# A change to a kernel

A Trainium2 kernel in raw Bass. Each change is traced through the code before it is run; then its result is given, and at the end why.

## The inputs

From the reference program:

~~~python
D_MODEL = 1024
BATCH = 1
SEQ = 1024
DEPTH = 1
CHUNK = 64
D_MIX = D_MODEL
RWKV_HEADS = 8
RWKV_HEAD_DIM = 64
RWKV_WIDTH = RWKV_HEADS * RWKV_HEAD_DIM
DECAY_RANK = 64
A_RANK = 64
GATE_RANK = 128
GN_EPS = 64e-5
ATTN_HEADS = 8
ATTN_HEAD_DIM = 64
ATTN_WIDTH = ATTN_HEADS * ATTN_HEAD_DIM
IDX_HEADS = 8
IDX_DIM = 64
MAX_TOPK = 256
Q_BLOCK = 64
REL_BUCKETS = 32
REL_MAX_DISTANCE = 128
D_FF = 4 * D_MODEL
PLE_DIM = 256
NORM_EPS = 1e-6
LN_EPS = 1e-6
NEG_INF = -1e30
RWKV_SPLITS = (RWKV_WIDTH, DECAY_RANK, RWKV_WIDTH, RWKV_WIDTH, A_RANK, GATE_RANK)
RWKV_COLS = sum(RWKV_SPLITS)
DSA_SPLITS = (ATTN_WIDTH, ATTN_WIDTH, ATTN_WIDTH, IDX_HEADS * IDX_DIM, IDX_DIM, IDX_HEADS)
DSA_COLS = sum(DSA_SPLITS)
IN_COLS = RWKV_COLS + DSA_COLS
kernel_name = 'hybrid_rwkv7_dsa_stream_block'
_drawn_inputs = setup_inputs
def setup_inputs(seed: int = 0) -> dict:
    key = jax.random.key(seed)
    ks = iter(jax.random.split(key, 32))
    nrm = lambda shape, s: jax.random.normal(next(ks), shape, jnp.float32) * s
    gain = lambda shape: 1.0 + nrm(shape, 0.05)
    H, N = RWKV_HEADS, RWKV_HEAD_DIM
    return {
        'x': nrm((BATCH, SEQ, D_MODEL), 1.0),
        'p': nrm((DEPTH, BATCH, SEQ, PLE_DIM), 1.0),
        'w_in': nrm((DEPTH, D_MODEL, IN_COLS), D_MODEL ** -0.5),
        'shift_mu': jax.random.uniform(next(ks), (DEPTH, RWKV_COLS), jnp.float32),
        'rwkv_w0': nrm((DEPTH, RWKV_WIDTH), 1.0) - 1.0,
        'rwkv_w2': nrm((DEPTH, DECAY_RANK, RWKV_WIDTH), 0.5 * DECAY_RANK ** -0.5),
        'rwkv_a0': nrm((DEPTH, RWKV_WIDTH), 0.1),
        'rwkv_a2': nrm((DEPTH, A_RANK, RWKV_WIDTH), 0.5 * A_RANK ** -0.5),
        'rwkv_g2': nrm((DEPTH, GATE_RANK, RWKV_WIDTH), GATE_RANK ** -0.5),
        'rwkv_k_k': 0.85 + nrm((DEPTH, RWKV_WIDTH), 0.05),
        'rwkv_k_a': 1.0 + nrm((DEPTH, RWKV_WIDTH), 0.05),
        'rwkv_r_k': nrm((DEPTH, H, N), 0.1),
        'rwkv_ln_g': gain((DEPTH, RWKV_WIDTH)),
        'rwkv_ln_b': nrm((DEPTH, RWKV_WIDTH), 0.02),
        'idx_k_ln_g': gain((DEPTH, IDX_DIM)),
        'idx_k_ln_b': nrm((DEPTH, IDX_DIM), 0.02),
        'rel_bias': nrm((REL_BUCKETS, ATTN_HEADS), 0.5),
        'w_out': nrm((DEPTH, D_MIX, D_MODEL), D_MIX ** -0.5),
        'w_ffn1': nrm((DEPTH, D_MODEL, D_FF), D_MODEL ** -0.5),
        'w_ffn2': nrm((DEPTH, D_FF, D_MODEL), D_FF ** -0.5),
        'w_ple': nrm((DEPTH, PLE_DIM, D_MODEL), PLE_DIM ** -0.5),
        'w_ple_gate': nrm((DEPTH, D_MODEL, D_MODEL), D_MODEL ** -0.5),
        'norm_mix_pre': gain((DEPTH, D_MODEL)),
        'norm_mix_post': gain((DEPTH, D_MODEL)),
        'norm_ffn_pre': gain((DEPTH, D_MODEL)),
        'norm_ffn_post': gain((DEPTH, D_MODEL)),
        'norm_ple_pre': gain((DEPTH, D_MODEL)),
        'norm_ple_post': gain((DEPTH, D_MODEL)),
    }
def setup_inputs(seed=0):
    import zlib
    import numpy as np
    out = dict(_drawn_inputs(seed))
    spreads = {}
    factors = {'rwkv_k_k': 19.687,
     'rwkv_ln_b': 4.167,
     'idx_k_ln_g': 2.935,
     'idx_k_ln_b': 19.26,
     'norm_ple_pre': 5.697}
    for name, (base, spread) in spreads.items():
        noise = np.random.default_rng([zlib.crc32(name.encode()), seed]).standard_normal(out[name].shape)
        drawn = base * np.exp(spread * noise) if base else spread * noise
        out[name] = __import__('jax').numpy.asarray(drawn.astype(out[name].dtype))
    for name, factor in factors.items():
        out[name] = (out[name] * factor).astype(out[name].dtype)
    return out
~~~

## The kernel

This version passes the check below. Parts that the changes do not touch are left out, as marked.

~~~python
from contextlib import ExitStack
import numpy as np
import concourse.bass as bass
from concourse import mybir
from concourse.alu_op_type import AluOpType as ALU
F32 = mybir.dt.float32
F32R = mybir.dt.float32r
U32 = mybir.dt.uint32
I32 = mybir.dt.int32
ACT = mybir.ActivationFunctionType
AX = mybir.AxisListType
P = 128
SEQ = 1024
D = 1024
KB = D // P
# ... lines 16 to 19 left out
TILES = SEQ // P
CHUNK = 64
HEADS = 8
PAIRS = HEADS // 2
# ... lines 24 to 31 left out
WA_BLK, G_BLK, PAIR_BLK = 0, 1, 2
QI_BLK, KI_BLK, AV_BLK, Q_BLK, AK_BLK = 14, 18, 19, 23, 27
ZBLKS = 31
# ... lines 35 to 45 left out
BWIN = 2 * P
# ... lines 47 to 50 left out
class Scope(ExitStack):
    made = 0
    def __init__(self, nc):
        super().__init__()
        self.nc = nc
        Scope.made += 1
        self.tag = Scope.made
        self.numbers = []
    def sb(self, name, shape, dtype):
        return self.enter_context(self.nc.sbuf_tensor(f"{name}_{self.tag}", shape, dtype))
    def pb(self, name, shape, dtype):
        return self.enter_context(self.nc.psum_tensor(f"{name}_{self.tag}", shape, dtype))
    def sem(self, name):
        if not self.numbers:
            self.callback(self.clear)
        got = self.enter_context(self.nc.semaphore(f"{name}_{self.tag}"))
        self.numbers.append(got.num)
        return got
    def clear(self):
        nums = sorted(self.numbers)
        first = nums[0]
        for a, b in zip(nums, nums[1:] + [None]):
            if b != a + 1:
                self.nc.sync.sem_clear(range(first, a + 1))
                first = b
class Link:
    def __init__(self, eng, sem):
        self.eng, self.sem, self.done, self.base, self.n = eng, sem, 0, 0, 0
# ... lines 79 to 119 left out
def norm_block(nc, src, gain, eps_t, ones, hi=None, lo=None, add_to=None):
    with Scope(nc) as ctx:
# ... lines 122 to 127 left out
        summed = ctx.sem("norm_summed")
        rooted = ctx.sem("norm_rooted")
# ... lines 130 to 136 left out
        def _(act):
            for h in range(NH):
                for k in range(KB):
                    n = h * KB + k
                    if n >= 4:
                        act.wait_ge(summed, n - 3)
                    act.activation(sq[:, n % 4, :], src[:, k, h * HALF:(h + 1) * HALF], ACT.Square).then_inc(squared, 1)
            for h in range(NH):
                act.wait_ge(summed, (h + 1) * KB)
                act.activation(root[:, h, :], sums[:, h, :], ACT.Sqrt, scale=1.0 / D, bias=eps_t[:, 0:1]).then_inc(rooted, 1)
            if hi is not None:
                for n, (h, k) in enumerate(steps):
                    act.wait_ge(scaled, n + 1)
                    act.activation(hi[:, k, h * HALF:(h + 1) * HALF], out[:, n % 4, :], ACT.Copy).then_inc(rounded, 1)
        @block.tensor
        def _(pe):
            for n, (h, k) in enumerate(steps):
                pe.wait_ge(squared, n + 1)
                pe.matmul(sums[:, h, :], ones[:, :], sq[:, n % 4, :], start=(k == 0), stop=(k == KB - 1)).then_inc(summed, 1)
        @block.vector
        def _(dve):
            for h in range(NH):
                dve.wait_ge(rooted, h + 1)
# ... lines 160 to 168 left out
        def _(pool):
            for n, (h, k) in enumerate(steps):
                cut = slice(h * HALF, (h + 1) * HALF)
                if hi is not None:
                    pool.wait_ge(rounded, n + 1)
                    pool.tensor_tensor(lo[:, k, cut], out[:, n % 4, :], hi[:, k, cut].bitcast(F32), ALU.subtract).then_inc(written, 1)
                else:
                    pool.wait_ge(scaled, n + 1)
                    pool.tensor_tensor(add_to[:, k, cut], add_to[:, k, cut], out[:, n % 4, :], ALU.add).then_inc(written, 1)
class Weights:
    def __init__(self, nc, ctx, name):
        self.raw = ctx.sb(f"{name}_raw", [P, 2, KB * P], F32)
        self.hi = [ctx.sb(f"{name}_hi{u}", [P, KB * P], F32R) for u in range(2)]
        self.lo = [ctx.sb(f"{name}_lo{u}", [P, KB * P], F32R) for u in range(2)]
        self.loaded = [ctx.sem(f"{name}_loaded{u}") for u in range(2)]
        self.rounded = ctx.sem(f"{name}_rounded")
        self.split = ctx.sem(f"{name}_split")
        self.multiplied = ctx.sem(f"{name}_multiplied")
    def credit_split(self, pool):
        pool.sem_inc(self.split, 2)
    def credit_multiplied(self, pe):
        pe.sem_inc(self.multiplied, 2)
    def load(self, sp, tile, j, u):
        sp.wait_ge(self.split, j + 1)
        sp.dma_start(self.raw[:, u, :], tile).then_inc(self.loaded[u], 16)
    def round(self, act, j, i, u):
        act.wait_ge(self.loaded[u], i * 16 + 16)
        act.wait_ge(self.multiplied, j + 1)
        act.activation(self.hi[u][:, :], self.raw[:, u, :], ACT.Copy).then_inc(self.rounded, 1)
    def remainder(self, pool, j, u):
        pool.wait_ge(self.rounded, j + 1)
        pool.tensor_tensor(self.lo[u][:, :], self.raw[:, u, :], self.hi[u][:, :].bitcast(F32), ALU.subtract).then_inc(self.split, 1)
def dense(pe, acc, w, u, hi, lo, kblocks, width, m):
    for h in range(NH):
        cut = slice(h * HALF, (h + 1) * HALF)
        for k in range(kblocks):
            col = slice(k * width + m * P, k * width + (m + 1) * P)
            pe.matmul(acc[:, cut], w.hi[u][:, col], hi[:, k, cut], start=(k == 0), stop=False)
            pe.matmul(acc[:, cut], w.hi[u][:, col], lo[:, k, cut], start=False, stop=False)
# ... lines 208 to 220 stand in the diff
            self.w.load(sp, self.io["w_in"][self.first + u], u, u)
    def store(self, sp, j, u, more=True):
        if more:
            self.w.load(sp, self.io["w_in"][j + (self.first + 2)], j + 2, u)
        sp.wait_ge(self.copied, j + 3)
        sp.dma_start(self.zT[j + self.first], self.z[:, u, :]).then_inc(self.stored[u], 16)
    def wait_stored(self, sp, j):
        for u in range(2):
            sp.wait_ge(self.stored[u], 16 * (1 + (j + 2 - u) // 2))
    def multiply(self, pe, j, u):
        pe.wait_ge(self.w.split, j + 3)
        pe.wait_ge(self.copied, j + 1)
        dense(pe, self.acc[:, u, :], self.w, u, *self.h, KB, P, 0).then_inc(self.w.multiplied, 1)
    def credit_copied(self, act):
        act.sem_inc(self.copied, 2)
    def copy(self, act, j, i, u):
        act.wait_ge(self.w.multiplied, j + 3)
        act.wait_ge(self.stored[u], i * 16 + 16)
        act.activation(self.z[:, u, :], self.acc[:, u, :], ACT.Copy).then_inc(self.copied, 1)
# ... lines 240 to 247 left out
def ffn(nc, io, hi, lo, total):
# ... lines 249 to 251 left out
    with Scope(nc) as ctx:
# ... lines 253 to 257 left out
        acc = ctx.pb("ffn_acc", [P, 2, 2, SEQ], F32)
# ... lines 259 to 280 left out
        def _(pe):
            w.credit_multiplied(pe)
            with pe.Fori(0, CHUNKS) as c:
                for n in range(UNITS):
# ... lines 285 to 287 left out
                    if n < CB4:
                        dense(pe, acc[:, u, 0, :], w, u, hi, lo, KB, P, 0).then_inc(w.multiplied, 1)
                    else:
# ... lines 291 to 293 left out
                        dense(pe, acc[:, u, 1, :], w, u, fh, fl, CB4, 2 * P, 1).then_inc(w.multiplied, 1)
        @block.vector
        def _(dve):
            link = Link(dve, own)
            link(dve.memset(total[:, :, :], 0.0))
            dve.sem_inc(read, 2)
            with dve.Fori(0, CHUNKS) as c:
                link.enter(c, 2 * CB4)
                for n in range(UNITS):
                    j, u = c * UNITS + n, n % 2
                    dve.wait_ge(w.multiplied, j + 3)
                    if n < CB4:
                        dve.tensor_scalar(relu[:, :], acc[:, u, 0, :], 0.0, None, ALU.max).then_inc(read, 1)
# ... lines 307 to 309 left out
                        dve.tensor_tensor(fl[:, n, :], sq[:, :], fh[:, n, :].bitcast(F32), ALU.subtract).then_inc(chunk, 1)
                        dve.wait_ge(chunk, c * CB4 + n + 1)
                    else:
                        m = 2 * (n - CB4)
                        dve.tensor_tensor(total[:, m:m + 2, :], total[:, m:m + 2, :], acc[:, u, :, :], ALU.add).then_inc(read, 1)
                        dve.wait_ge(read, j + 3)
                link.leave(2 * CB4, CHUNKS)
def dense_to(nc, src, hi, lo, out):
    with Scope(nc) as ctx:
        w = Weights(nc, ctx, "w_square")
        acc = ctx.pb("square_acc", [P, 2, SEQ], F32)
        copied = ctx.sem("square_copied")
# ... lines 322 to 336 left out
        def _(pe):
            w.credit_multiplied(pe)
            for j, i, u in block_steps(pe, KB):
                pe.wait_ge(w.split, j + 3)
                pe.wait_ge(copied, j + 1)
                dense(pe, acc[:, u, :], w, u, hi, lo, KB, P, 0).then_inc(w.multiplied, 1)
        @block.vector
        def _(dve):
            dve.sem_inc(copied, 2)
            for j, i, u in block_steps(dve, KB):
                dve.wait_ge(w.multiplied, j + 3)
                dve.tensor_copy(out[:, j, :], acc[:, u, :]).then_inc(copied, 1)
def split_rows(nc, src, blocks, hi, lo):
    with Scope(nc) as ctx:
# ... lines 351 to 358 left out
        def _(act):
            act.wait_ge(loaded, 16)
            for k in range(blocks):
                act.activation(hi[:, k, :], raw[:, k, :], ACT.Copy).then_inc(rounded, 1)
# ... lines 363 to 367 left out
def per_layer(nc, io, hi, lo, out):
    PB = PLE // P
    with Scope(nc) as outer:
# ... lines 371 to 376 left out
        with Scope(nc) as ctx:
            w = Weights(nc, ctx, "w_gate")
            gate = ctx.sb("gate", [P, 2, SEQ], F32)
            acc = ctx.pb("gate_acc", [P, 2, 2, SEQ], F32)
# ... lines 381 to 384 left out
            def _(sp):
                for j in range(KB):
                    w.load(sp, io["w_gate"][j], j, j % 2)
            @block.scalar
            def _(act):
                w.round(act, 0, 0, 0)
                for j in range(KB):
                    if j + 1 < KB:
                        w.round(act, j + 1, (j + 1) // 2, (j + 1) % 2)
                    act.wait_ge(w.multiplied, j + 3)
                    if j >= 2:
                        act.wait_ge(read, j - 1)
                    act.activation(gate[:, j % 2, :], acc[:, j % 2, 0, :], ACT.Sigmoid).then_inc(gated, 1)
# ... lines 398 to 403 left out
            def _(pe):
                w.credit_multiplied(pe)
                for j in range(KB):
# ... lines 407 to 411 left out
                    for h in range(NH):
                        cut = slice(h * HALF, (h + 1) * HALF)
                        for k in range(PB):
                            pe.matmul(acc[:, u, 1, cut], wh[:, k, col], ph[:, k, cut], start=(k == 0), stop=False)
                            pe.matmul(acc[:, u, 1, cut], wh[:, k, col], pl[:, k, cut], start=False, stop=False)
                            pe.matmul(acc[:, u, 1, cut], wl[:, k, col], ph[:, k, cut], start=False, stop=(k == PB - 1))
                    dense(pe, acc[:, u, 0, :], w, u, hi, lo, KB, P, 0).then_inc(w.multiplied, 1)
            @block.vector
            def _(dve):
                for j in range(KB):
                    dve.wait_ge(gated, j + 1)
                    dve.tensor_tensor(out[:, j, :], gate[:, j % 2, :], acc[:, j % 2, 1, :], ALU.mult).then_inc(read, 1)
A_T, R_T, B_T, K_T, V_T, BONUS, GATE = range(7)
def project_and_prepare(nc, io, zT, hi, lo, out, rw, ends):
# ... lines 426 to 434 stand in the diff
        rate, a = ctx.sb("decay_rate", [P, SEQ], F32), ctx.sb("a", [P, SEQ], F32)
        csum, before = ctx.sb("rate_sum", [P, SEQ], F32), ctx.sb("rate_sum_before", [P, SEQ], F32)
        e_c = ctx.sb("exp_c", [P, SEQ], F32)
        e_neg, e_before = rate, before
        kk, sq = ctx.sb("kk", [P, SEQ], F32), ctx.sb("kk_squared", [P, SEQ], F32)
        root, inv, mix = sq, sq, diff
        keep = ctx.sb("keep_within_chunk", [P, SEQ], F32)
        same_head = ctx.sb("same_head", [P, P], F32)
        par = ctx.sb("pair_parameters", [P, 8], F32)
        one_less_ka = ctx.sb("one_less_k_a", [P, 1], F32)
        mu_wg = ctx.sb("mu_wg", [P, 2], F32)
# ... lines 446 to 455 stand in the diff
            with eng.Fori(0, PAIRS // 2) as i:
                for e in range(2):
                    first = HEAD + 3 * e
                    yield i * 2 + e, [(i * 6 + first + b, i * 3 + (first + b) // 2, (first + b) % 2) for b in range(4)], i, e
        @block.sync
        def _(sp):
# ... lines 462 to 510 stand in the diff
                act.activation(a[:, :], ps_a[:, :], ACT.Sigmoid, bias=par[:, A0:A0 + 1]).then_inc(gates, 1)
# ... lines 512 to 540 stand in the diff
                    last = pe.matmul(ps[:, cut], lhs, rhs[:, cut], start=True, stop=True)
# ... lines 542 to 549 stand in the diff
                pe.wait_ge(gates, p * 2 + 2)
                both(ps_g, g2[:, :], sg).then_inc(low_rank, 1)
                pe.wait_ge(squares, p + 1)
                both(ps_k, same_head[:, :], sq).then_inc(normed, 1)
                for j, _, u in blocks[1:3]:
                    proj.multiply(pe, j, u)
            for j in range(COUNT - 2, COUNT):
                proj.multiply(pe, j, j % 2)
        @block.gpsimd
        def _(pool):
            v = out[:, V_T, :]
            w.credit_split(pool)
            for j in range(HEAD + 1):
                w.remainder(pool, j, j % 2)
            pool.sem_inc(vmixed, 1)
# ... lines 565 to 573 stand in the diff
                pool.wait_ge(shifted, p * 2 + 2)
                pool.tensor_tensor(v, v, zv[:, 1:SEQ + 1], ALU.add).then_inc(vmixed, 1)
                w.remainder(pool, blocks[3][0], blocks[3][2])
            w.remainder(pool, COUNT - 1, (COUNT - 1) % 2)
        @block.vector
        def _(dve):
            link = Link(dve, own)
            for z in (zr, zk, zv):
                link(dve.memset(z[:, 0:1], 0.0))
# ... lines 583 to 601 stand in the diff
                dve.tensor_scalar(kk[:, :], k[:, :], par[:, K_K:K_K + 1], None, ALU.mult).then_inc(kk_ready, 1)
                dve.wait_ge(kk_ready, p + 1)
                link(dve.tensor_tensor(diff[:, :], zr[:, 0:SEQ], zr[:, 1:SEQ + 1], ALU.subtract))
                link(dve.scalar_tensor_tensor(r[:, :], diff[:, :], par[:, MU_R:MU_R + 1], zr[:, 1:SEQ + 1], ALU.mult, ALU.add))
                dve.wait_ge(gates, p * 2 + 2)
                dve.tensor_tensor_scan(csum[:, :], keep[:, :], rate[:, :], 0.0, ALU.mult, ALU.add).then_inc(summed, 1)
                dve.wait_ge(summed, p * 2 + 1)
                dve.tensor_tensor(before[:, :], csum[:, :], rate[:, :], ALU.subtract).then_inc(summed, 1)
# ... lines 610 to 622 stand in the diff
                dve.tensor_tensor(out[:, R_T, :], r[:, :], e_c[:, :], ALU.mult)
                dve.tensor_tensor(out[:, B_T, :], a[:, :], e_neg[:, :], ALU.mult)
                dve.tensor_tensor(out[:, K_T, :], k[:, :], e_neg[:, :], ALU.mult).then_inc(done, 1)
                link.leave(PER, PAIRS)
def rwkv_chunks(nc, io, rw, ends, yT, loaded):
    G = 2
    with Scope(nc) as ctx:
        tab = ctx.sb("shape_table", [P, CW], F32)
        ident = tab[:, CI:CI + P]
# ... lines 632 to 643 left out
        ln = ctx.sb("group_norm_gain_bias", [P, PAIRS, 2, P], F32)
# ... lines 645 to 662 left out
        on = per_group("o_normed", [P, P])
        yo = [[ctx.sb(f"y_out{g}{u}", [P, P], F32) for u in range(2)] for g in range(G)]
        bank = [[ctx.pb(f"bank{g}{b}", [P, HALF], F32) for b in range(4)] for g in range(G)]
        names = ("transposed", "laid_out", "v_copied", "products", "products1", "masked", "inverse_start",
                 "level_x", "level_x_copied", "level_sum", "level_added", "g_done", "g_copied", "wu_done",
                 "wu_copied", "ptmt_done", "n_done", "ptmt_copied", "state0_done", "state0", "o_done", "state1_done",
                 "state1", "stats", "rooted", "o_ready", "o_transposed", "unit_done", "chain")
        s = [{n: ctx.sem(f"{n}{g}") for n in names} for g in range(G)]
        stored = [[ctx.sem(f"y_stored{g}{u}") for u in range(2)] for g in range(G)]
# ... lines 672 to 680 left out
        def _(pool):
            for q, i, u, n in units(pool):
                for g in range(G):
                    p = q + g * (PAIRS // G)
                    pool.wait_ge(s[g]["unit_done"], n + 1)
                    pool.dma_start(inp[g][u][:, :, :], rw[p, i * 2 + u]).then_inc(loaded[g][u], 16)
                    for c in range(2):
                        pool.dma_start(dec[g][u][(1 - c) * N:(2 - c) * N, :],
                                       ends[p, i * 4 + (2 * u + c), :].rearrange("(e k) -> k e", e=2),
                                       allow_slow_non_contiguous=True).then_inc(loaded[g][u], 16)
        @block.sync
        def _(sp):
            sp.dma_start(tab[:, :], io["table"]).then_inc(tab_ld, 16)
            sp.dma_start(ln[:, :, :, :], io["ln"].rearrange("q p x c -> p q x c")).then_inc(tab_ld, 16)
            for q, i, u, n in units(sp):
                for g in range(G):
                    sp.wait_ge(s[g]["unit_done"], n + 3)
                    sp.dma_start(yT[q + g * (PAIRS // G), :, bass.ds(i * 2 * P + u * P, P)], yo[g][u][:, :]).then_inc(stored[g][u], 16)
            for g in range(G):
                for u in range(2):
                    sp.wait_ge(stored[g][u], 16 * (PAIRS // G) * (TILES // 2) + 16)
# ... lines 702 to 915 left out
def index_prepare(nc, io, zT, kiT, wi, near):
    with Scope(nc) as ctx:
# ... lines 918 to 931 left out
        loaded, own, biased, bias_out, skewed, nearly, kt_done, kt_copied, rooted, twice_done, ki_done = [
# ... lines 933 to 962 left out
        def _(act):
            act.wait_ge(kt_copied, 2)
            act.activation(sd[:, :], mv[:, :, 1], ACT.Sqrt, bias=ln_eps[:, 0:1]).then_inc(rooted, 1)
        @block.vector
        def _(dve):
# ... lines 968 to 979 left out
            for h in range(HEADS):
                dve.wait_ge(biased, h + 1)
                dve.tensor_scalar(vec[:, h, :], ps_b[:, h % 2, 0:BVEC], ps_b[:, h % 2, 0:1], None, ALU.subtract).then_inc(bias_out, 1)
            dve.wait_ge(rooted, 1)
# ... lines 984 to 990 left out
def values_by_time(nc, io, zT, va):
    with Scope(nc) as ctx:
        ident = ctx.sb("identity", [P, P], F32)
        zv = ctx.sb("z_values", [P, PAIRS, SEQ], F32)
# ... lines 995 to 999 left out
        def _(sp):
            sp.dma_start(ident[:, :], io["table"][:, CI:CI + P]).then_inc(loaded, 16)
            sp.dma_start(zv[:, :, :], zT[AV_BLK:AV_BLK + PAIRS].rearrange("b f s -> f b s")).then_inc(loaded, 16)
# ... lines 1003 to 1010 left out
        def _(act):
            for p in range(0, PAIRS, 2):
                act.wait_ge(v_done, p + 1)
                act.activation(va[:, :, p, :], ps_v[:, p, :].rearrange("s (t f) -> s t f", t=TILES), ACT.Copy).then_inc(v_copied, 1)
        @block.vector
        def _(dve):
            for p in range(1, PAIRS, 2):
                dve.wait_ge(v_done, p + 1)
                dve.tensor_copy(va[:, :, p, :], ps_v[:, p, :].rearrange("s (t f) -> s t f", t=TILES)).then_inc(v_copied, 1)
def index_scores(nc, io, zT, kiT, wi, score, causal):
    tiles = list(range(FIRST, TILES))
    with Scope(nc) as ctx:
# ... lines 1023 to 1026 left out
        cl, multiplied, relued, summed, own = [ctx.sem(n) for n in ("causal_loaded", "multiplied", "relued", "summed", "own")]
        block = ctx.enter_context(nc.Block())
        @block.sync
        def _(sp):
            sp.dma_start(causal[:, :], io["causal"]).then_inc(cl, 16)
            for j, t in enumerate(tiles):
                if j >= 2:
                    sp.wait_ge(multiplied, (j - 1) * HEADS)
                sp.dma_start(qi[:, j % 2, :, :], zT[QI_BLK:QI_BLK + PAIRS, :, t * P:(t + 1) * P].rearrange("b f q -> f b q")).then_inc(loaded[j % 2], 16)
        @block.tensor
        def _(pe):
            for j, t in enumerate(tiles):
                keys = (t + 1) * P
                pe.wait_ge(loaded[j % 2], 16 * (j // 2 + 1))
                for h in range(HEADS):
# ... lines 1042 to 1047 left out
                    last.then_inc(multiplied, 1)
        @block.scalar
        def _(act):
            for j, t in enumerate(tiles):
                keys = (t + 1) * P
                for h in range(HEADS):
                    n = j * HEADS + h
                    act.wait_ge(multiplied, n + 1)
                    if n >= 2:
                        act.wait_ge(summed, n - 1)
                    act.activation(rl[:, n % 2, 0:keys], ps[:, n % 2, 0:keys], ACT.Relu, scale=IDX ** -0.5).then_inc(relued, 1)
        @block.vector
        def _(dve):
            link = Link(dve, own)
            for j, t in enumerate(tiles):
                keys = (t + 1) * P
                for h in range(HEADS):
# ... lines 1065 to 1068 left out
                    else:
                        ins = dve.scalar_tensor_tensor(score[t][:, :], rl[:, n % 2, 0:keys], wi[:, t, h:h + 1], score[t][:, :], ALU.mult, ALU.add)
                    ins.then_inc(summed, 1)
                    dve.wait_ge(summed, n + 1)
                if j == 0:
                    dve.wait_ge(cl, 16)
                link(dve.scalar_tensor_tensor(score[t][:, keys - BWIN:keys], causal[:, :], FMIN, score[t][:, keys - BWIN:keys], ALU.mult, ALU.add))
def project_and_select(nc, io, zT, hi, lo, score, mask, causal):
    tiles = list(range(FIRST, TILES))
# ... lines 1078 to 1084 stand in the diff
        thr = ctx.sb("threshold", [P, T], F32)
        count, need = ctx.sb("count", [P, T], F32), ctx.sb("need", [P, T], F32)
        above, equal, rank, ones = [ctx.sb(n, [P, SEQ], F32) for n in ("above", "equal", "rank", "ones_row")]
        own = ctx.sem("own")
        block = ctx.enter_context(nc.Block())
        @block.sync
        def _(sp):
            proj.start_loads(sp)
            for j, i, u in block_steps(sp, COUNT - 2):
                proj.store(sp, j, u)
            for j in (COUNT - 2, COUNT - 1):
                proj.store(sp, j, j % 2, more=False)
            proj.wait_stored(sp, COUNT - 1)
        @block.scalar
        def _(act):
            proj.credit_copied(act)
            w.round(act, 0, 0, 0)
            for j, i, u in block_steps(act, COUNT - 2):
                w.round(act, j + 1, i + u, 1 - u)
                proj.copy(act, j, i, u)
            w.round(act, COUNT - 1, COUNT // 2 - 1, 1)
            for j in (COUNT - 2, COUNT - 1):
                proj.copy(act, j, j // 2, j % 2)
        @block.gpsimd
        def _(pool):
            w.credit_split(pool)
            for j, i, u in block_steps(pool, COUNT):
                w.remainder(pool, j, u)
        @block.tensor
        def _(pe):
            w.credit_multiplied(pe)
            for j, i, u in block_steps(pe, COUNT):
                proj.multiply(pe, j, u)
# ... lines 1118 to 1151 left out
def attend(nc, io, zT, yT, mask, va, near, loaded):
    with Scope(nc) as ctx:
# ... lines 1154 to 1167 left out
        stored = [ctx.sem(f"y_stored{u}") for u in range(2)]
        (il, scaled, scored, far_set, biased, maxed, negated, exped, turned, turned_copied, weighted, own, o_ready, o_turned,
         done) = [ctx.sem(n) for n in ("ident_loaded", "q_scaled", "scored", "far_set", "biased", "maxed", "negated", "exped", "turned",
# ... lines 1171 to 1179 left out
        def _(sp):
            sp.dma_start(ident[:, :], io["table"][:, CI:CI + P]).then_inc(il, 16)
            for t, i, u, n in pairs(sp):
                sp.wait_ge(done, n + 3)
                sp.dma_start(yT[i * 2 + (PAIRS + u), :, t * P:(t + 1) * P], yo[u][:, :]).then_inc(stored[u], 16)
            for u in range(2):
                sp.wait_ge(stored[u], 16 + 16 * TILES * PAIRS // 2)
        @block.gpsimd
        def _(pool):
            for t, i, u, n in pairs(pool):
                keys = (t + 1) * P
                w = min(keys, BWIN)
                pool.wait_ge(done, n + 1)
                pool.dma_start(kT[u][:, 0:keys], zT[i * 2 + (AK_BLK + u), :, 0:keys]).then_inc(loaded[u], 16)
                pool.dma_start(qT[u][:, :], zT[i * 2 + (Q_BLK + u), :, t * P:(t + 1) * P]).then_inc(loaded[u], 16)
                for e in range(2):
                    pool.wait_ge(maxed, n * 2 + (e + 1))
                    pool.tensor_tensor(mh[e][:, keys - w:keys], mask[t][:, keys - w:keys], near[:, i * 4 + (2 * u + e), BWIN - w:BWIN], ALU.add).then_inc(biased, 1)
        @block.tensor
        def _(pe):
            pe.wait_ge(il, 16)
            for t, i, u, n in pairs(pe):
# ... lines 1202 to 1210 left out
                for e in range(2):
# ... lines 1212 to 1217 left out
                    if e == 0:
                        pe.wait_ge(done, n + 2)
# ... lines 1220 to 1226 left out
        def _(act):
            for t, i, u, n in pairs(act):
                keys = (t + 1) * P
                act.wait_ge(loaded[u], i * 32 + (t * (PAIRS // 2) + 1) * 32)
# ... lines 1231 to 1275 left out
def store_x(nc, x, out):
    with Scope(nc) as ctx:
        stored = ctx.sem("x_stored")
# ... lines 1279 to 1283 left out
def build(nc, io, zT, yT, parts="zradwfp"):
    with Scope(nc) as ctx:
# ... lines 1286 to 1301 left out
        if "z" in parts:
            rw = nc.dram_tensor("rwkv_factors", (PAIRS, TILES, P, 7, P), F32, kind="Internal").ap()
            ends = nc.dram_tensor("chunk_decays", (PAIRS, SEQ // CHUNK, P), F32, kind="Internal").ap()
            with Scope(nc) as c2:
                held = c2.sb("factors_then_masks", [P, 7 * SEQ], F32)
                near = held[:, 0:HEADS * BWIN].rearrange("p (h c) -> p h c", h=HEADS)
                first = [HEADS * BWIN + t * (t + 1) // 2 * P for t in range(TILES + 1)]
                mask = [held[:, first[t]:first[t + 1]] for t in range(TILES)]
                with Scope(nc) as c3:
                    hi = c3.sb("h_hi", [P, KB, SEQ], F32R)
                    lo = c3.sb("h_lo", [P, KB, SEQ], F32R)
# ... lines 1313 to 1328 left out
        with Scope(nc) as c2:
            x = c2.sb("x", [P, KB, SEQ], F32)
            hi = c2.sb("h_hi", [P, KB, SEQ], F32R)
            lo = c2.sb("h_lo", [P, KB, SEQ], F32R)
# ... lines 1333 to 1347 left out
def lay_out(inputs):
    a = {k: np.asarray(v) for k, v in inputs.items()}
    w_in = a["w_in"][0]
# ... lines 1351 to 1354 left out
    w_in = np.concatenate([w_in[:, cols], pad, w_in[:, np.concatenate([av, q, ak])]], 1)
# ... lines 1356 to 1370 left out
        "w_in": tiles(w_in, KB),
# ... lines 1372 to 1388 left out
def kernel(**inputs):
# ... lines 1390 to 1393 left out
    io = {n: nc.dram_tensor(n, v.shape, mybir.dt.from_np(v.dtype), kind="ExternalInput").ap() for n, v in arrays.items()}
    io["out"] = nc.dram_tensor("out", (P, KB, SEQ), F32, kind="ExternalOutput").ap()
    zT = nc.dram_tensor("zT", (ZBLKS, P, SEQ), F32, kind="Internal").ap()
# ... lines 1397 to 1401 left out
~~~

## The check

Each version is built for the chip and then run in the instruction-level simulator with its race detector on. The run must end, and the outputs must be finite and agree with the reference within bounds. A version can fail by a data race, a semaphore race, a deadlock, NaN or inf, wrong values, a read of memory that it has not written, or a refusal by the build. The simulator fills memory that was never written with NaN and refuses most reads of bytes that still belong to an earlier tile.

## Change 1, to the kernel above

~~~diff
--- before.py
+++ after.py
@@ -208,13 +208,13 @@
             last = pe.matmul(acc[:, cut], w.lo[u][:, col], hi[:, k, cut], start=False, stop=(k == kblocks - 1))
     return last
 class Projection:
-    def __init__(self, nc, ctx, io, zT, hi, lo, first, count):
+    def __init__(self, nc, ctx, io, zT, hi, lo, first, own_place=True):
         self.w = Weights(nc, ctx, "w_in")
-        self.io, self.zT, self.h, self.first, self.count = io, zT, (hi, lo), first, count
-        self.z = ctx.sb("z_out", [P, 2, SEQ], F32)
+        self.io, self.zT, self.h, self.first = io, zT, (hi, lo), first
+        self.z = ctx.sb("z_out", [P, 2, SEQ], F32) if own_place else None
         self.acc = ctx.pb("z_acc", [P, 2, SEQ], F32)
         self.copied = ctx.sem("z_copied")
-        self.stored = [ctx.sem(f"z_stored{u}") for u in range(2)]
+        self.stored = [ctx.sem(f"z_block_stored{u}") for u in range(2)]
     def start_loads(self, sp):
         for u in range(2):
             sp.sem_inc(self.stored[u], 16)
@@ -426,9 +426,10 @@
     HEAD = PAIR_BLK + 3
     COUNT = KI_BLK + 1
     with Scope(nc) as ctx:
-        proj = Projection(nc, ctx, io, zT, hi, lo, 0, COUNT)
+        zr, zk, zv = z = [ctx.sb(n, [P, SEQ + 1], F32) for n in ("z_r", "z_k", "z_v")]
+        place = lambda j: (2, 1)[j] if j < PAIR_BLK else (j - PAIR_BLK) % 3
+        proj = Projection(nc, ctx, io, zT, hi, lo, 0, own_place=False)
         w = proj.w
-        zr, zk, zv = [ctx.sb(n, [P, SEQ + 1], F32) for n in ("z_r", "z_k", "z_v")]
         diff = ctx.sb("shift_diff", [P, SEQ], F32)
         wa, sg = ctx.sb("tanh_zw_and_za", [P, SEQ], F32), ctx.sb("sigmoid_zg", [P, SEQ], F32)
         r, k = ctx.sb("r", [P, SEQ], F32), ctx.sb("k", [P, SEQ], F32)
@@ -446,10 +447,12 @@
         w2a2, g2 = ctx.sb("w2a2_pair", [P, P], F32), ctx.sb("g2_pair", [P, P], F32)
         ps_w, ps_a = [ctx.pb(n, [P, SEQ], F32) for n in ("ps_w_and_g", "ps_a_and_norm")]
         ps_g, ps_k = ps_w, ps_a
-        ldw, ldz, ldp, mixed_wg, acted_wg = [ctx.sem(n) for n in ("ld_wg", "ld_z", "ld_par", "mixed_wg", "acted_wg")]
+        ldw, ldp, mixed_wg, acted_wg = [ctx.sem(n) for n in ("ld_wg", "ld_par", "mixed_wg", "acted_wg")]
         own, low_rank, gates, summed, exped, squares, normed, rooted, shifted, done, stored, vmixed, copied = [
             ctx.sem(n) for n in ("own", "low_rank", "gates", "rates_summed", "exped", "squares", "norms_summed",
                                  "rooted", "v_shifted", "factors_done", "stored", "v_mixed", "gate_copied")]
+        zstored = [ctx.sem(f"z_stored{b}") for b in range(3)]
+        ends_stored = ctx.sem("ends_stored")
         kk_ready, wait_passed = ctx.sem("kk_ready"), ctx.sem("wait_passed")
         block = ctx.enter_context(nc.Block())
         def steps(eng):
@@ -462,49 +465,45 @@
             proj.start_loads(sp)
             for dst, src in ((mu_wg, io["mu_wg"]), (same_head, io["table"][:, CB:CB + P])):
                 sp.dma_start(dst[:, :], src).then_inc(ldw, 16)
-            for j in range(HEAD):
-                proj.store(sp, j, j % 2)
-                if j == G_BLK + 1:
-                    proj.wait_stored(sp, G_BLK)
-                    sp.dma_start(zr[:, 1:SEQ + 1], zT[WA_BLK]).then_inc(ldw, 16)
-                    sp.dma_start(zk[:, 1:SEQ + 1], zT[G_BLK]).then_inc(ldw, 16)
-            sp.wait_ge(mixed_wg, 2)
+            for j in range(2, HEAD + 2):
+                proj.w.load(sp, io["w_in"][j], j, j % 2)
             for p, blocks, i, e in steps(sp):
                 sp.wait_ge(done, p + 1)
-                sp.wait_ge(vmixed, p + 1)
-                for u in range(2):
-                    sp.wait_ge(proj.stored[u], i * 48 + 16 * (1 + (HEAD + 3 * e + 1 - u) // 2))
-                sp.dma_start(zk[:, 1:SEQ + 1], zT[p * 3 + (PAIR_BLK + 1)]).then_inc(ldz, 16)
-                sp.dma_start(zr[:, 1:SEQ + 1], zT[p * 3 + PAIR_BLK]).then_inc(ldz, 16)
-                sp.dma_start(zv[:, 1:SEQ + 1], zT[p * 3 + (PAIR_BLK + 2)]).then_inc(ldz, 16)
                 sp.dma_start(par[:, :], io["pair"][p]).then_inc(ldp, 16)
                 sp.dma_start(w2a2[:, :], io["w2a2"][p]).then_inc(ldp, 16)
                 sp.dma_start(g2[:, :], io["g2"][p]).then_inc(ldp, 16)
-                for j, _, u in blocks[:3]:
-                    proj.store(sp, j, u)
-                sp.wait_ge(done, p + 2)
-                sp.wait_ge(vmixed, p + 2)
-                sp.wait_ge(copied, p + 2)
-                for q in range(7):
-                    sp.dma_start(rw[p, :, :, q, :].rearrange("i f t -> f i t"), out[:, q, :].rearrange("f (i t) -> f i t", i=TILES)).then_inc(stored, 16)
-                sp.dma_start(ends[p].rearrange("c f -> f c"), e_c[:, CHUNK - 1:SEQ:CHUNK], allow_slow_non_contiguous=True).then_inc(stored, 16)
+                for b, (j, _, u) in enumerate(blocks[:3]):
+                    proj.w.load(sp, io["w_in"][j + 2], j + 2, u)
+                    sp.wait_ge(proj.copied, j + 3)
+                    sp.dma_start(zT[j], z[b][:, 1:SEQ + 1]).then_inc(zstored[b], 16)
             for j in range(COUNT - 2, COUNT):
-                proj.store(sp, j, j % 2, more=False)
-            proj.wait_stored(sp, COUNT - 1)
-            sp.wait_ge(stored, 128 + PAIRS * 128)
+                sp.wait_ge(proj.copied, j + 3)
+                sp.dma_start(zT[j], z[place(j)][:, 1:SEQ + 1]).then_inc(zstored[place(j)], 16)
+            for b in range(3):
+                sp.wait_ge(zstored[b], 16 + 16 * PAIRS + (16 if b < 2 else 0))
+            sp.wait_ge(stored, 112 + PAIRS * 112)
+            sp.wait_ge(ends_stored, 16 + PAIRS * 16)
         @block.scalar
         def _(act):
+            def copy(j, b, u):
+                act.wait_ge(w.multiplied, j + 3)
+                act.activation(z[b][:, 1:SEQ + 1], proj.acc[:, u, :], ACT.Copy).then_inc(proj.copied, 1)
             proj.credit_copied(act)
             w.round(act, 0, 0, 0)
             for j in range(HEAD):
                 w.round(act, j + 1, (j + 1) // 2, (j + 1) % 2)
-                proj.copy(act, j, j // 2, j % 2)
-                if j == HEAD - 2:
+                if j == PAIR_BLK + 1:
+                    act.wait_ge(mixed_wg, 2)
+                copy(j, place(j), j % 2)
+                if j == PAIR_BLK + 1:
                     act.wait_ge(mixed_wg, 2)
                     act.activation(wa[0:N, :], out[0:N, 0, :], ACT.Tanh).then_inc(acted_wg, 1)
                     act.activation(wa[N:P, :], out[N:P, 0, :], ACT.Copy).then_inc(acted_wg, 1)
                     act.activation(sg[:, :], out[:, 1, :], ACT.Sigmoid).then_inc(acted_wg, 1)
             for p, blocks, _, _ in steps(act):
+                def copy_next(b):
+                    act.wait_ge(zstored[b], p * 16 + 16)
+                    copy(blocks[b][0], b, blocks[b][2])
                 w.round(act, *blocks[1])
                 act.wait_ge(low_rank, p * 3 + 2)
                 act.activation(rate[:, :], ps_w[:, :], ACT.Sigmoid, bias=par[:, W0:W0 + 1]).then_inc(gates, 1)
@@ -512,29 +511,38 @@
                 act.wait_ge(kk_ready, p + 1)
                 act.activation(sq[:, :], kk[:, :], ACT.Square).then_inc(squares, 1)
                 w.round(act, *blocks[2])
-                proj.copy(act, *blocks[0])
+                act.wait_ge(summed, p * 2 + 1)
+                copy_next(0)
                 act.wait_ge(normed, p + 1)
                 act.activation(root[:, :], ps_k[:, :], ACT.Sqrt).then_inc(rooted, 1)
                 act.wait_ge(summed, p * 2 + 2)
+                act.wait_ge(ends_stored, p * 16 + 16)
                 act.activation(e_c[:, :], csum[:, :], ACT.Exp, scale=-KAPPA).then_inc(exped, 1)
                 act.activation(e_neg[:, :], csum[:, :], ACT.Exp, scale=KAPPA).then_inc(exped, 1)
                 act.activation(e_before[:, :], before[:, :], ACT.Exp, scale=-KAPPA).then_inc(exped, 1)
                 act.wait_ge(low_rank, p * 3 + 3)
-                act.wait_ge(stored, p * 128 + 128)
+                act.wait_ge(stored, p * 112 + 112)
                 act.activation(out[:, GATE, :], ps_g[:, :], ACT.Copy).then_inc(copied, 1)
                 w.round(act, *blocks[3])
-                proj.copy(act, *blocks[1])
-                proj.copy(act, *blocks[2])
+                copy_next(1)
+                act.wait_ge(done, p + 2)
+                act.wait_ge(vmixed, p + 2)
+                act.wait_ge(copied, p + 2)
+                act.dma_start(ends[p].rearrange("c f -> f c"), e_c[:, CHUNK - 1:SEQ:CHUNK], allow_slow_non_contiguous=True).then_inc(ends_stored, 16)
+                for q in range(7):
+                    act.dma_start(rw[p, :, :, q, :].rearrange("i f t -> f i t"), out[:, q, :].rearrange("f (i t) -> f i t", i=TILES)).then_inc(stored, 16)
+                copy_next(2)
             w.round(act, COUNT - 1, (COUNT - 1) // 2, (COUNT - 1) % 2)
             for j in range(COUNT - 2, COUNT):
-                proj.copy(act, j, j // 2, j % 2)
+                act.wait_ge(zstored[place(j)], PAIRS * 16 + 16)
+                copy(j, place(j), j % 2)
         @block.tensor
         def _(pe):
             w.credit_multiplied(pe)
             for j in range(HEAD):
                 proj.multiply(pe, j, j % 2)
             pe.wait_ge(acted_wg, 3)
-            pe.wait_ge(ldw, 64)
+            pe.wait_ge(ldw, 32)
             def both(ps, lhs, rhs):
                 for h in range(NH):
                     cut = slice(h * HALF, (h + 1) * HALF)
@@ -542,8 +550,8 @@
                 return last
             for p, blocks, _, _ in steps(pe):
                 pe.wait_ge(ldp, p * 48 + 48)
-                pe.wait_ge(done, p + 1)
                 pe.wait_ge(copied, p + 1)
+                pe.wait_ge(rooted, p + 1)
                 both(ps_w, w2a2[0:N, :], wa[0:N, :]).then_inc(low_rank, 1)
                 both(ps_a, w2a2[N:P, :], wa[N:P, :]).then_inc(low_rank, 1)
                 proj.multiply(pe, blocks[0][0], blocks[0][2])
@@ -565,9 +573,9 @@
             for p, blocks, _, _ in steps(pool):
                 w.remainder(pool, blocks[1][0], blocks[1][2])
                 w.remainder(pool, blocks[2][0], blocks[2][2])
-                pool.wait_ge(ldz, p * 48 + 48)
+                pool.wait_ge(proj.copied, p * 3 + (HEAD + 2))
                 pool.wait_ge(ldp, p * 48 + 48)
-                pool.wait_ge(stored, p * 128 + 128)
+                pool.wait_ge(stored, p * 112 + 112)
                 pool.tensor_tensor(v, zv[:, 0:SEQ], zv[:, 1:SEQ + 1], ALU.subtract).then_inc(shifted, 1)
                 pool.wait_ge(shifted, p * 2 + 1)
                 pool.tensor_tensor(v, v, par[:, MU_V:MU_V + 1].broadcast_to([P, SEQ]), ALU.mult).then_inc(shifted, 1)
@@ -583,19 +591,23 @@
             link(dve.memset(keep[:, :], 1.0))
             link(dve.memset(keep[:, 0:SEQ:CHUNK], 0.0))
             dve.sem_inc(done, 1)
-            dve.sem_inc(stored, 128)
+            dve.sem_inc(stored, 112)
+            dve.sem_inc(ends_stored, 16)
             dve.sem_inc(copied, 1)
-            dve.wait_ge(ldw, 64)
-            link(dve.tensor_tensor(diff[:, :], zr[:, 0:SEQ], zr[:, 1:SEQ + 1], ALU.subtract))
-            dve.scalar_tensor_tensor(out[:, 0, :], diff[:, :], mu_wg[:, 0:1], zr[:, 1:SEQ + 1], ALU.mult, ALU.add).then_inc(mixed_wg, 1)
-            dve.wait_ge(mixed_wg, 1)
-            link(dve.tensor_tensor(diff[:, :], zk[:, 0:SEQ], zk[:, 1:SEQ + 1], ALU.subtract))
-            dve.scalar_tensor_tensor(out[:, 1, :], diff[:, :], mu_wg[:, 1:2], zk[:, 1:SEQ + 1], ALU.mult, ALU.add).then_inc(mixed_wg, 1)
+            dve.sem_inc(rooted, 1)
+            for b in range(3):
+                dve.sem_inc(zstored[b], 16)
+            dve.wait_ge(ldw, 32)
+            for j, x in ((WA_BLK, zv), (G_BLK, zk)):
+                dve.wait_ge(proj.copied, j + 3)
+                link(dve.tensor_tensor(diff[:, :], x[:, 0:SEQ], x[:, 1:SEQ + 1], ALU.subtract))
+                dve.scalar_tensor_tensor(out[:, j, :], diff[:, :], mu_wg[:, j:j + 1], x[:, 1:SEQ + 1], ALU.mult, ALU.add).then_inc(mixed_wg, 1)
+                dve.wait_ge(mixed_wg, j + 1)
             dve.wait_ge(acted_wg, 3)
             with dve.Fori(0, PAIRS) as p:
                 PER = 11
                 link.enter(p, PER)
-                dve.wait_ge(ldz, p * 48 + 48)
+                dve.wait_ge(proj.copied, p * 3 + (HEAD + 1))
                 dve.wait_ge(ldp, p * 48 + 48)
                 link(dve.tensor_tensor(diff[:, :], zk[:, 0:SEQ], zk[:, 1:SEQ + 1], ALU.subtract))
                 link(dve.scalar_tensor_tensor(k[:, :], diff[:, :], par[:, MU_K:MU_K + 1], zk[:, 1:SEQ + 1], ALU.mult, ALU.add))
@@ -610,13 +622,13 @@
                 link(dve.tensor_scalar(one_less_ka[:, :], par[:, K_A:K_A + 1], -1.0, 1.0, ALU.mult, ALU.add))
                 link(dve.tensor_scalar(mix[:, :], a[:, :], par[:, K_A:K_A + 1], one_less_ka[:, 0:1], ALU.mult, ALU.add))
                 link(dve.tensor_tensor(k[:, :], k[:, :], mix[:, :], ALU.mult))
-                dve.wait_ge(rooted, p + 1)
+                dve.wait_ge(rooted, p + 2)
                 link(dve.tensor_scalar(root[:, :], root[:, :], 1e-12, None, ALU.max))
                 link(dve.reciprocal(inv[:, :], root[:, :]))
                 link(dve.tensor_tensor(kk[:, :], kk[:, :], inv[:, :], ALU.mult))
                 link(dve.tensor_tensor(a[:, :], a[:, :], kk[:, :], ALU.mult))
                 dve.wait_ge(exped, p * 3 + 3)
-                dve.wait_ge(stored, p * 128 + 128)
+                dve.wait_ge(stored, p * 112 + 112)
                 dve.sem_inc(wait_passed, 1)
                 dve.scalar_tensor_tensor(out[:, BONUS, :], r[:, :], par[:, R_K:R_K + 1], k[:, :], ALU.mult, ALU.mult)
                 dve.scalar_tensor_tensor(out[:, A_T, :], kk[:, :], -1.0, e_before[:, :], ALU.mult, ALU.mult)
@@ -1078,7 +1090,7 @@
     T = len(tiles)
     COUNT = ZBLKS - AV_BLK
     with Scope(nc) as ctx:
-        proj = Projection(nc, ctx, io, zT, hi, lo, AV_BLK, COUNT)
+        proj = Projection(nc, ctx, io, zT, hi, lo, AV_BLK)
         w = proj.w
         junk = {t: ctx.sb(f"compared{t}", [P, (t + 1) * P], mybir.dt.bfloat16) for t in tiles}
         bit, cur, cand, low31, sel = [ctx.sb(n, [P, T], U32) for n in ("bit", "prefix", "candidate", "low31", "bit_kept")]
~~~

### Trace

1. Hunks in order.
 - `Projection`: `count` dropped; `z_out` optional; semaphores renamed `z_block_stored{u}`.
 - `project_and_prepare` setup: `zr, zk, zv` become the copy targets; `place(j)` added; `own_place=False`.
 - Semaphores: `ldz` removed; `zstored[3]` and `ends_stored` added.
 - SP: reloads from `zT` removed, stores now read `z[b]`, factor stores gone.
 - ACT: `copy` writes `z[b]`; `copy_next`; factor and `ends` DMAs move here; `stored` goes from 128 to 112 per pair.
 - PE: `ldw` 64 to 32; `done` wait replaced by `rooted` p+1.
 - Pool: `ldz` replaced by `proj.copied`.
 - DVE: new credits, warm-up loop over zv and zk, `rooted` p+2.
 - `project_and_select`: argument list only.

2. Indices. COUNT = 19, HEAD = 5. `steps` gives j = 5..8, 8..11, 11..14, 14..17 for p = 0..3. `place` gives 0→zv, 1→zk, 2→zr, 3→zk, 4→zv. Blocks 5+3p, 6+3p, 7+3p go to z[0], z[1], z[2], and 17→zr, 18→zk. Pair p uses blocks 2+3p (r), 3+3p (k), 4+3p (v), matching those places. `self.count` has no use in the printed methods. Names `z_block_stored` and `z_stored` differ within one scope.

3. Are the values there when read? `proj.copied` is 2 by credit, and j+3 after block j. DVE waits p*3+6: at p=0 that is block 3 (k), at p=1 block 6, at p=3 block 12. r is one block earlier, so it is covered. Pool waits p*3+7: blocks 4, 7, 13. Column 0 comes from linked memsets that precede the DVE credits; pool's `stored` >= 112 follows those. The copies write columns 1..SEQ only, so they do not meet the memsets.

4. Warm-up. DVE waits copied 3 for block 0 in zv and 4 for block 1 in zk. ACT waits `mixed_wg` 2 before copying block 3 over zk, and block 4 over zv comes later still. `diff` is rewritten only after `mixed_wg` 1. `ldw` now has exactly two DMAs, 32. PE can multiply block 3 once block 1 is copied, and block 4 once block 2 is; round 4 needs block 2 multiplied. No cycle.

5. Is a z buffer overwritten while a reader is active?
 - zr: `copy_next(0)` waits `summed` p*2+1. The scan follows both linked zr reads.
 - zk: `copy_next(1)` comes after `summed` p*2+2; the zk reads are linked earlier.
 - zv: `copy_next(2)` follows `vmixed` p+2, the pool's last zv read.
 - The store DMA reading the old contents is covered by `zstored[b]` >= p*16+16: p=0 is the credit, p=1 needs block 5, 6 or 7 stored. The tail needs 80, which is the credit plus four stores.
 The zr, zk and zv overwrites are ordered.

6. SP lost `vmixed` before loading `par`. Can a load overwrite `par[:, MU_V]` while pool reads it? SP at iteration p waits `done` p+1 only. But in iteration p-1 it waited `proj.copied` for blocks[2], and that copy is issued after `act.wait_ge(vmixed, p + 2)` of that iteration. The p=0 load has no earlier reader. DVE and ACT uses of `par` finish before `done`. g2 and w2a2 reads precede `both(ps_k...)` on PE, whose result leads through `rooted` to `done`; matmuls complete in program order as the Trainium skill's TensorE page states. Ordered.

7. PE lost `done`. What did it protect?
 - ps_w: its last reader is the gate copy, giving `copied` p+1.
 - ps_a: its last reader is the Sqrt, giving `rooted` p+1 with the credit of 1. DVE's own wait moves to p+2, which is right.
 - rate and e_neg are one buffer, rewritten by ACT's Sigmoid at p+1 while DVE reads e_neg in B_T and K_T at p. ACT itself now waits `done` p+2 at the end of iteration p. The same wait covers `a`, sq and e_before.
 - Within an iteration, `gates` p*2+2 still guards ps_g and ps_k.

8. Moved DMAs on ACT. Before them ACT waits `done` p+2, `vmixed` p+2 and `copied` p+2. e_c was written by ACT, so program order alone would not show completion; DVE's `exped` p*3+3 precedes `done`, so it has completed. GATE is covered by `copied`, V_T by `vmixed`. The five DVE planes rest on K_T, issued last; the Trainium skill's TensorE page calls DVE strict FIFO. The next write to e_c waits `ends_stored` p*16+16, and the next writes to `out` wait `stored` p*112+112 on DVE, pool and ACT. Seven DMAs give 112, and every wait asks for a full total. SBUF and DRAM operands are legal for an ACT-issued DMA without cast or transpose.

9. Can a wait be met by the wrong increment? At p=0 `stored` >= 112 is DVE's credit, since DMA increments follow DVE's `done` and pool's `vmixed`. `rooted` >= 1 at PE is the credit, because ACT's increment needs `normed` from PE later. `copied` >= 1 likewise precedes `low_rank` 3. A `zstored[b]` DMA needs a copy that has already passed the wait. The next `ldp` loads follow all three readers' waits. One in-flight store per `zstored[b]`.

10. Deadlock, p=0. SP loads 7 once block 5 is split (pool pre-loop), then waits copied 8. ACT rounds 6 and 7; 7 needs block 5 multiplied, which PE does before waiting `gates`. The scan needs only gates already issued, so block 5 is copied. SP then loads 8 after block 6 is split, before waiting for copy 6; ACT rounds 8 with block 6 multiplied (needs block 4 copied). Then `done` 2 needs `exped` 3 and `rooted` 2, both issued; `vmixed` 2 needs remainders 6 and 7, also available. SP loads 9 after split 7 and waits for copy 7, which PE can multiply after copy 5. At p=1, round 9 finds its load, and PE's block 8 finds copy 6 and split 8.

11. Middle and last. p=2 repeats this with blocks 11..14. p=3 loads 16, 17, 18; load 18 needs split of 16. Round 18 needs block 16 multiplied, which needs block 14 copied. Multiply 17 needs copy 15, multiply 18 needs copy 16. Final waits: `zstored` 96, 96, 80; `stored` 560; `ends_stored` 80, equal to totals.

12. Later consumers. Blocks 0..4 no longer reach `zT`. Printed readers use QI_BLK 14..17 and AV_BLK onward; 14..18 are stored here and 19 onward by the second projection, whose `z` remains. The body of `index_prepare` is left out, so its exact zT reads are unseen; KI_BLK is stored. Space falls by 8 KiB in SBUF; PSUM is unchanged. `link` still runs 11 times per pair. The net growth of three semaphores in this scope stays far below what `rwkv_chunks` opens.

13. Weighing. No fault was found. The riskiest new access is the reload of `par` without a direct `vmixed` wait, closed by SP's wait on `proj.copied` for blocks[2]; next is the Sigmoid over `rate`, closed by `act.wait_ge(done, p + 2)`. The forecast is a pass, with the remaining doubt in unseen lines and builder limits on ACT.

Verdict before the run: it passes the check (chance of passing: 87 in 100).

### Result

The version passed the check.

## Why change 1 passed

A near version failed with a data race:

~~~text
RaceCondition: Single-core race (core 0)
WRITE(exp_c_8) without proper synchronization with prior op READ(exp_c_8) that updates stored_8 to 256, but this WRITE only waited on stored_8 >= 128. The prior op is SDMA packets on HWDGE queue of Activation (qActDynamicHW) engines 0,1,2,3,4,5,6,7,8,9,10,11,12,13,14,15 (#7 on engine 0).
[cut]
~~~

From that version to this one (the hunks that bear on the fault; 3 others are left out):

~~~diff
--- before.py
+++ after.py
@@ -453,4 +453,5 @@
                                  "rooted", "v_shifted", "factors_done", "stored", "v_mixed", "gate_copied")]
         zstored = [ctx.sem(f"z_stored{b}") for b in range(3)]
+        ends_stored = ctx.sem("ends_stored")
         kk_ready, wait_passed = ctx.sem("kk_ready"), ctx.sem("wait_passed")
         block = ctx.enter_context(nc.Block())
@@ -515,9 +517,10 @@
                 act.activation(root[:, :], ps_k[:, :], ACT.Sqrt).then_inc(rooted, 1)
                 act.wait_ge(summed, p * 2 + 2)
+                act.wait_ge(ends_stored, p * 16 + 16)
                 act.activation(e_c[:, :], csum[:, :], ACT.Exp, scale=-KAPPA).then_inc(exped, 1)
                 act.activation(e_neg[:, :], csum[:, :], ACT.Exp, scale=KAPPA).then_inc(exped, 1)
                 act.activation(e_before[:, :], before[:, :], ACT.Exp, scale=-KAPPA).then_inc(exped, 1)
                 act.wait_ge(low_rank, p * 3 + 3)
-                act.wait_ge(stored, p * 128 + 128)
+                act.wait_ge(stored, p * 112 + 112)
                 act.activation(out[:, GATE, :], ps_g[:, :], ACT.Copy).then_inc(copied, 1)
                 w.round(act, *blocks[3])
@@ -526,7 +529,7 @@
                 act.wait_ge(vmixed, p + 2)
                 act.wait_ge(copied, p + 2)
+                act.dma_start(ends[p].rearrange("c f -> f c"), e_c[:, CHUNK - 1:SEQ:CHUNK], allow_slow_non_contiguous=True).then_inc(ends_stored, 16)
                 for q in range(7):
                     act.dma_start(rw[p, :, :, q, :].rearrange("i f t -> f i t"), out[:, q, :].rearrange("f (i t) -> f i t", i=TILES)).then_inc(stored, 16)
-                act.dma_start(ends[p].rearrange("c f -> f c"), e_c[:, CHUNK - 1:SEQ:CHUNK], allow_slow_non_contiguous=True).then_inc(stored, 16)
                 copy_next(2)
             w.round(act, COUNT - 1, (COUNT - 1) // 2, (COUNT - 1) % 2)
@@ -589,5 +592,6 @@
             link(dve.memset(keep[:, 0:SEQ:CHUNK], 0.0))
             dve.sem_inc(done, 1)
-            dve.sem_inc(stored, 128)
+            dve.sem_inc(stored, 112)
+            dve.sem_inc(ends_stored, 16)
             dve.sem_inc(copied, 1)
             dve.sem_inc(rooted, 1)
~~~

The place most easily broken is `e_c`. The DMA that reads it for `ends[p]` is now issued from ACT at the end of iteration p, and the next ACT Exp in iteration p+1 overwrites it. Queue order on ACT does not hold that Exp back until the DMA has read. `act.wait_ge(ends_stored, p * 16 + 16)` before the Exp does: at p=1 it asks for 32, the credit of 16 plus the first DMA's full 16.

The near version had no such wait. At p=1 ACT's latest wait on `stored` was the 128 from p=0, and its wait for 256 stood after the Exps. The message says exactly this: the WRITE waited on `stored_8 >= 128`, while the READ takes it to 256. The separate semaphore lets the Exp wait for one DMA, while the seven factor stores are awaited before `out` is rewritten and, by SP, at the end.

The rule is to wait for an SP- or ACT-issued DMA's full completion count before a compute instruction overwrites its source, unless a later completion on the same queue and engines, already waited for, shows that its reads finished. It rests on the DMA skill page, which names the completion semaphore as the ordering a kernel author has, and on the message.

In the earlier passing kernel the `ends` DMA was on SP, followed there by the `ldp` loads on which the next iteration depends. That page says a later completion on one queue of one engine implies that earlier reads finished. Likely this protected `e_c`; the message does not say.

On a chip. No chip run of this version is shown, and a pass in the simulator leaves that open.

The trace in hindsight. The forecast was right. Step 8 decided it: "The next write to e_c waits `ends_stored` p*16+16", which is the line the near version lacked. Step 6's doubt over reloading `par` is settled for the checker: SP's wait on `proj.copied` for blocks[2] follows ACT's `vmixed` wait. Recounts agree: final values 96, 96, 80, 560 and 80, and a net growth of three semaphores. Step 12 rested on the left-out body of `index_prepare`. The last step ranked `par` and `rate` as riskiest and did not name `e_c`, though step 8 had closed it.

To carry over. When a DMA that reads a buffer moves to another issuing queue, find the buffer's next writer and check that a wait for that DMA's full count stands before the write, since later loads on the old queue may have been the only protection.
